# A change to a kernel

A Trainium2 kernel in Tile. Each change is traced through the code before it is run; then its result is given, and at the end why.

## The inputs

From the reference program:

~~~python
D_MODEL = 1024
BATCH = 1
SEQ = 1024
DEPTH = 1
CHUNK = 64
EPS = 1e-6
CONV_CH = D_MODEL
CONV_WIDTH = 31
SGU_CH = D_MODEL
SGU_GROUPS = 8
SGU_GROUP_CH = SGU_CH // SGU_GROUPS
SGU_BLOCK = 128
IN_WIDTH = 2 * CONV_CH + 2 * SGU_CH + 2 * D_MODEL
PEER_HEADS = 8
PEER_N_KEYS = 128
PEER_N_EXPERTS = PEER_N_KEYS * PEER_N_KEYS
PEER_TOPK = 16
PEER_D_KEY = 256
PEER_D_HALF = PEER_D_KEY // 2
PEER_TOKEN_BLOCK = 128
kernel_name = "hybrid_conv_sgu_peer_adaln_block"
_drawn_inputs = setup_inputs
def setup_inputs(seed: int = 0) -> dict:
    key = jax.random.key(seed)
    ks = jax.random.split(key, 24)
    f32 = jnp.float32
    L, D = DEPTH, D_MODEL
    def nrm(k, shape, scale):
        return jax.random.normal(k, shape, f32) * scale
    return {
        "x": nrm(ks[0], (BATCH, SEQ, D), 1.0),
        "c": nrm(ks[1], (BATCH, D), 1.0),
        "w_ada": nrm(ks[2], (L, D, 6 * D), 0.5 * D ** -0.5),
        "b_ada": nrm(ks[3], (L, 6 * D), 0.01),
        "g_norm1": 1.0 + nrm(ks[4], (L, D), 0.02),
        "w_in": nrm(ks[5], (L, D, IN_WIDTH), D ** -0.5),
        "conv_dw_w": nrm(ks[6], (L, CONV_WIDTH, CONV_CH), CONV_WIDTH ** -0.5),
        "conv_dw_b": nrm(ks[7], (L, CONV_CH), 0.01),
        "conv_ln_g": 1.0 + nrm(ks[8], (L, CONV_CH), 0.02),
        "conv_ln_b": nrm(ks[9], (L, CONV_CH), 0.01),
        "w_conv_out": nrm(ks[10], (L, CONV_CH, D), CONV_CH ** -0.5),
        "sgu_ln_g": 1.0 + nrm(ks[11], (L, SGU_CH), 0.02),
        "sgu_ln_b": nrm(ks[12], (L, SGU_CH), 0.01),
        "w_spatial": nrm(ks[13], (L, SGU_GROUPS, SGU_BLOCK, SGU_BLOCK), SGU_BLOCK ** -0.5),
        "b_spatial": 1.0 + nrm(ks[14], (L, SGU_GROUPS, SGU_BLOCK), 0.02),
        "w_sgu_out": nrm(ks[15], (L, SGU_CH, D), SGU_CH ** -0.5),
        "w_out": nrm(ks[16], (L, D, D), D ** -0.5),
        "g_norm2": 1.0 + nrm(ks[17], (L, D), 0.02),
        "w_query": nrm(ks[18], (L, D, PEER_HEADS * PEER_D_KEY), D ** -0.5),
        "sub_keys": nrm(ks[19], (L, PEER_HEADS, 2, PEER_N_KEYS, PEER_D_HALF), PEER_D_HALF ** -0.5),
        "expert_u": nrm(ks[20], (L, PEER_N_EXPERTS, D), D ** -0.5),
        "expert_v": nrm(ks[21], (L, PEER_N_EXPERTS, D), 1.0),
        "g_final": 1.0 + nrm(ks[22], (D,), 0.02),
    }
def setup_inputs(seed=0):
    import zlib
    import numpy as np
    out = dict(_drawn_inputs(seed))
    spreads = {}
    factors = {'g_norm1': 3.98,
     'conv_dw_b': 64.0,
     'conv_ln_g': 200.0,
     'conv_ln_b': 200.0,
     'sgu_ln_g': 99.017,
     'sgu_ln_b': 200.0,
     'b_spatial': 85.835,
     'g_final': 22.046,
     'g_norm2': 46.895}
    for name, (base, spread) in spreads.items():
        noise = np.random.default_rng([zlib.crc32(name.encode()), seed]).standard_normal(out[name].shape)
        drawn = base * np.exp(spread * noise) if base else spread * noise
        out[name] = jnp.asarray(drawn.astype(out[name].dtype))
    for name, factor in factors.items():
        out[name] = (out[name] * factor).astype(out[name].dtype)
    return out
~~~

## The kernel

This version passes the check below. Parts that the changes do not touch are left out, as marked.

~~~python
from contextlib import ExitStack
import concourse.bass as bass
import concourse.tile as tile
from concourse import mybir
from concourse.masks import make_identity
F32 = mybir.dt.float32
F32R = mybir.dt.float32r
BF16 = mybir.dt.bfloat16
I32 = mybir.dt.int32
U32 = mybir.dt.uint32
AF = mybir.ActivationFunctionType
OP = mybir.AluOpType
AX = mybir.AxisListType
P = 128
D = 1024
J = D // P
T = 1024
EPS = 1e-6
CW = 31
H = 8
K = 16
NEG = -3.0e38
NDT = 5
NA = T // P - NDT
# ... lines 25 to 31 stand in the diff
NST = 4
NRAW = 2
NSO = 2
NPG = 3
NOH = NDT - NDD
NTK = 4
GI = 4
PATTERN = "rpprp" * 2
PRE = 4
# ... lines 41 to 47 stand in the diff
def size(ap):
    n = 1
    for s in ap.shape[1:]:
        n *= s
    return n
class Plan:
    LAT = {"pe": 0.62, "dve": 0.15, "act": 0.2, "pool": 0.08, "dma": 0.9}
    def __init__(self, nc):
        self.nc = nc
        self.t = {"pe": 0.0, "dve": 0.0, "act": 0.0, "pool": 0.0, "dma": 0.0, "sp": 0.0}
        self.regs, self.rings = {}, {}
        self.bg, self.tasks, self.epoch = [], [], 0
        self.table = 0
        self.lead = LEAD
        self.late = False
    @property
    def now(self):
        return self.t["pe"]
    def _rec(self, ap):
        tl = ap.tensor
        r = self.regs.get(ap.name)
        if r is None:
            base = 0.0
            tag = getattr(tl, "tag", None)
            if tag is not None:
                ring = self.rings.setdefault(tag, [])
                ring.append(ap.name)
                nb = tl.tag_meta.bufs
                if len(ring) > nb:
                    o = self.regs[ring.pop(0)]
                    base = max([o[0]] + [t for d in o[1:] for t in d.values()])
# ... lines 79 to 81 left out
    def _span(ap):
        dims = list(ap.ap)
        if ap.tensor.shape[0] == P and dims[0][0] >= 1 and len(dims) > 1:
            dims = dims[1:]
            lo = ap.offset % max(1, ap.ap[0][0])
        else:
            lo = ap.offset
        return lo, lo + sum((c - 1) * s for s, c in dims) + 1
    def ready(self, ap, eng=None, write=False):
        base, w, r = self._rec(ap)
        lo, hi = self._span(ap)
        t = base
        for d in ((w, r) if write else (w,)):
            for (a, b, e), x in d.items():
                if x > t and a < hi and lo < b and not (e == eng and (write or e == "pe")):
                    t = x
        return t
    def op(self, eng, cost, outs, ins):
        t = self.t[eng]
        who = "dma" if eng == "sp" else eng
        for ap in ins:
            t = max(t, self.ready(ap, eng))
        for ap in outs:
            t = max(t, self.ready(ap, who, True))
        self.t[eng] = end = t + cost
        if eng == "sp":
            self.t["dma"] = end = max(end + 0.65, self.t["dma"]) + self.xfer
            eng = "dma"
        x = end + self.LAT[eng]
        for ap in ins:
            r = self._rec(ap)[2]
            r[self._span(ap) + (eng,)] = x
        for ap in outs:
            _, w, r = self._rec(ap)
            lo, hi = self._span(ap)
            for d in (w, r):
                for k in [k for k in d if lo <= k[0] and k[1] <= hi]:
                    del d[k]
            w[(lo, hi, eng)] = x
        return x
    def mm(self, ps, w, x, start, stop):
        n = size(x)
        self.nc.tensor.matmul(ps, w, x, start=start, stop=stop)
        if w.dtype == F32:
            c = n / 600 + 0.01
        elif w.dtype == BF16:
            c = max(n, 64) / 2400 + 0.064
        else:
            c = max(n, 256) / 2400 + 0.0135
        return self.op("pe", c, [ps], [w, x])
# ... lines 132 to 160 left out
    def act(self, out, a, func, accum_out=None, **kw):
        aps = [kw[k] for k in ("bias", "scale") if hasattr(kw.get(k), "tensor")]
# ... lines 163 to 167 left out
        load = sets.get(func, self.table) != self.table
        self.table = sets.get(func, self.table)
        return self.op("act", (size(out) + 235) / 1200 + 0.093 * len(aps) + 1.3 * load,
                       [out] + ([] if accum_out is None else [accum_out]), [a] + aps)
    def acopy(self, out, a):
        self.nc.scalar.copy(out, a)
        return self.op("act", (size(out) + 235) / 1200, [out], [a])
# ... lines 175 to 178 left out
    def split(self, hi, lo, x):
        yield self.ready(x)
        yield self.acopy(hi, x)
        yield self.sub(lo, x, hi.bitcast(F32))
# ... lines 183 to 201 left out
    def add(self, gen, urgent=False, free=False):
        g = [gen, 0.0, False, -1 if free else 0 if urgent else 1]
        self.bg.append(g)
        return g
    def task(self, gen):
        g = [gen, 0.0, True, self.epoch]
# ... lines 208 to 210 left out
    def step(self, g):
        if not self.alive(g) or g[0].gi_running:
            return
        r = next(g[0], "end")
        if r == "end":
# ... lines 216 to 218 left out
    def tick(self):
        go = True
        while go:
            go = False
            now = max(self.now, self.t["dve"])
            for g in list(self.tasks):
                if g[1] <= now:
                    go = True
                    self.step(g)
            for g in sorted(self.bg, key=lambda g: g[3]):
                if g[1] <= self.now and (g[3] < 0 or self.t["dve"] <= self.now + self.lead):
# ... lines 230 to 237 left out
    def drain(self, gs, also=()):
        while any(self.alive(g) for g in gs):
            before = dict(self.t)
# ... lines 241 to 245 left out
            if before == self.t:
# ... lines 247 to 251 left out
def build(ctx, tc, I, O):
    nc = tc.nc
    out = O["out"]
    pl = Plan(nc)
# ... lines 256 to 262 left out
    NCA = NDD * P // TC
# ... lines 264 to 267 left out
    e_d = dram.tile([NA, P, P], I32, name="e_d")
# ... lines 269 to 277 left out
    iorep = cst.tile([P, P, NTK], BF16, name="iorep")
    nc.gpsimd.iota(iorep, pattern=[[1, P], [0, NTK]], base=0, channel_multiplier=0,
                   allow_small_or_imprecise_dtypes=True)
    tok = cst.tile([P, NDD], F32, name="tok")
# ... lines 282 to 286 left out
    for t in range(1, NDD):
        nc.vector.tensor_scalar(tok[:, t:t + 1], tok[:, 0:1], float(t * P * P * P), None, op0=OP.add)
    stored = set()
    def route(rp, t, dst):
        vals = rp.tile([P, H, 2, K], F32, name="vals", tag="vals")
        idx = rp.tile([P, H, 2, K], U32, name="idx", tag="idx")
        def top16(*rows):
            for lo in (0, 8):
                o = slice(lo, lo + 8)
                for v, ix, x in rows:
                    nc.vector.max(out=v[:, o], in_=x)
                    pl._v([v[:, o]], [x], size(x))
                for v, ix, x in rows:
                    nc.vector.max_index(out=ix[:, o], in_max=v[:, o], in_values=x)
                    pl._v([ix[:, o]], [x, v[:, o]], size(x) + 72)
                if lo == 0:
                    for v, ix, x in rows:
# ... lines 304 to 306 left out
        def fetch(q):
            while (t, q) not in stored:
                yield pl.now + 1.0
# ... lines 310 to 312 left out
        yield from fetch(0)
        yield from fetch(1)
        for q in range(4):
# ... lines 316 to 321 left out
            if q < 2:
                yield from fetch(q + 2)
# ... lines 324 to 338 left out
        gate, i1f, i2f = dst
# ... lines 340 to 380 left out
        pl.tt(gate.rearrange("p (h k) -> p h k", h=H), s, z.unsqueeze(2).to_broadcast([P, H, K]), OP.mult)
    class Scatter:
        NQ = P // NTK
        def __init__(self, sb, psp):
            self.sb, self.psp = sb, psp
            self.routed, self.tiles, self.pgs, self.evacd = [], [], {}, 0
            self.so, self.made = [], 0
            self.gens = [pl.add(self.prepare(), free=True), pl.add(self.produce()),
                         pl.add(self.multiply(), free=True), pl.add(self.evacuate(), free=True)]
        def prepare(self):
            for t in range(NDD, NDT):
                while not self.routed or len(self.tiles) > 0:
                    yield pl.now + 0.5
                r = self.routed.pop(0)
                yield max(pl.ready(x) for x in r)
                gT = self.sb.tile([P, P], F32, name="gT", tag="gT")
                iB = self.sb.tile([P, 2, P], BF16, name="iB", tag="iB")
                gB = self.sb.tile([P, 3, P], BF16, name="gB", tag="gB")
                pg = self.psp.tile([P, 512], F32, name="pg", tag="pg")
                for a, x in enumerate(r):
                    pl.tr(pg[:, a * P:(a + 1) * P], x, ident)
                pl.acopy(gT, pg[:, 0:P])
                pl.acopy(iB.rearrange("p a b -> p (a b)"), pg[:, P:3 * P])
                yield pl.acopy(gB[:, 0, :], gT)
                for i in (1, 2):
                    yield pl.tt(gT, gT, gB[:, i - 1, :], OP.subtract)
                    yield pl.acopy(gB[:, i, :], gT)
                self.tiles.append((gB, iB))
        def onehots(self, n):
            gB, iB = self.tiles[0]
# ... lines 411 to 417 stand in the diff
            return o1, o2, gB[:, :, sl]
        def scaled(self, o1, o2, g):
            so = self.sb.tile([P, 3, P, NTK], BF16, name="so", tag="so", bufs=NSO)
            yield max(pl.ready(o1), pl.ready(so, None, True))
            shp = [P, 3, P, NTK]
            pl.tt(so, o1.unsqueeze(1).to_broadcast(shp), g.unsqueeze(2).to_broadcast(shp), OP.mult, 0.5)
            return o2, so
        def produce(self):
            n, last = 0, None
            while n < NOH * self.NQ or last:
                if last:
                    while self.so:
                        yield pl.now + 0.2
                    r = yield from self.scaled(*last)
                    self.so.append(r)
                    last = None
                    if n % self.NQ == 0:
                        self.tiles.pop(0)
                if self.tiles:
                    last = yield from self.onehots(n)
                    n += 1
                    self.made = n
                else:
                    yield pl.now + 0.3
        def multiply(self):
            for n in range(NOH * self.NQ):
                while not self.so or n - self.evacd > NPG - 1:
                    yield pl.now + 0.1
                o2, so = self.so.pop(0)
                pg = self.psp.tile([P, 512], F32, name="pg", tag="pg").rearrange("p (t i) -> p t i", t=NTK)
                yield max(pl.ready(so), pl.ready(pg, None, True))
                for v in range(NTK):
                    for a in range(3):
                        pl.mm(pg[:, v, :], o2[:, :, v], so[:, a, :, v], a == 0, a == 2)
                self.pgs[n] = pg
        def evacuate(self):
            nq = TC // NTK
            for n in range(NOH * self.NQ):
                ch, q = divmod(n + NDD * self.NQ, nq)
                if q == 0:
                    sts = [self.sb.tile([P, P // 4, TC], F32, name="st", tag="st", bufs=NST) for _ in range(4)]
                while n not in self.pgs:
                    yield pl.now + 0.2
                pg = self.pgs.pop(n)
                yield pl.ready(pg)
                for a, st in enumerate(sts):
                    dst = st[:, :, q * NTK:(q + 1) * NTK].rearrange("p i t -> p t i")
                    if q == 0:
                        yield pl.ready(dst, None, True)
                    pl.acopy(dst, pg[:, :, a * 32:(a + 1) * 32])
                    if q == nq - 1:
                        yield pl.ready(dst)
                        pl.store(g_b[ch - NCA][:, a * 32 * TC:(a + 1) * 32 * TC], st.rearrange("p i t -> p (i t)"))
                self.evacd = n + 1
    SYNC = mybir.DependencyInfo(mybir.DependencyClass.Sync, mybir.DependencyReason.DATA)
    zeroed, heads = [], []
    pad = cst.tile([P, 1], F32, name="pad")
    def zeros(zt):
        for c in range(NCA):
            for x in range(0, P * TC, ZN * ZW):
                yield max(pl.now, pl.t["dma"])
                pl.load(g_a[c][:, x:x + ZN * ZW].rearrange("p (a b) -> p a b", a=ZN),
                        zt.unsqueeze(1).to_broadcast([P, ZN, ZW]))
                yield pl.now + 4.0
        zeroed.append(1)
    def scatter(gate, at):
        while not zeroed:
            yield pl.now + 2.0
        yield max(pl.ready(at), pl.ready(gate))
        before = []
        for h in range(H):
            now = []
            for k in range(h * K, (h + 1) * K):
                nc.gpsimd.memset(pad, 0.0)
                i = nc.gpsimd.indirect_dma_start(
                    out=g_1, out_offset=bass.IndirectOffsetOnAxis(ap=at[:, k:k + 1], axis=0),
                    in_=gate[:, k:k + 1], in_offset=None, compute_op=OP.add).ins
                tc.declare_no_dep(i, group="sc", keep=before, reason="other tokens, or other experts")
# ... lines 496 to 502 stand in the diff
        heads.append(before)
    def fence():
        x = rp.tile([P, 1], F32, name="fence", tag="fence")
        i = nc.gpsimd.memset(x, 0.0).ins
        for hs in heads:
            for o in hs:
                tc.add_manual_dep(i, o.name, SYNC, reason="sums of gates")
        return i
    rp = ctx.enter_context(tc.tile_pool(name="rp", bufs=1))
    fctx = ExitStack()
    ap1 = fctx.enter_context(tc.tile_pool(name="ap1", bufs=1))
    ap = fctx.enter_context(tc.tile_pool(name="ap", bufs=1))
    fc = fctx.enter_context(tc.tile_pool(name="fc", bufs=1))
    wp = fctx.enter_context(tc.tile_pool(name="wp", bufs=2))
    tp = fctx.enter_context(tc.tile_pool(name="tp", bufs=4))
    sctx = ExitStack()
    gsb = sctx.enter_context(tc.tile_pool(name="gsb", bufs=1, side="right"))
    psp = fctx.enter_context(tc.tile_pool(name="psp", bufs=8 - NPG, space=bass.MemoryType.PSUM))
    pgp = sctx.enter_context(tc.tile_pool(name="pgp", bufs=NPG, side="right", space=bass.MemoryType.PSUM))
    def psum():
        return psp.tile([P, 512], F32, name="ps", tag="ps")
    def cload(name, shape):
        t_ = fc.tile(shape, F32, name=name)
        pl.load(t_, I[name])
        return t_
    def flat(w):
        return w.rearrange("p j c -> p (j c)")
    def weights():
# ... lines 531 to 534 left out
        yield from w_v()
        for b in range(len(BLOCKS)):
# ... lines 537 to 550 left out
            if b + 1 < len(BLOCKS):
                yield from w_v()
            for j in range(J):
                if b + 1 < len(BLOCKS):
                    yield "w_av", (j)
                    yield "w_ag", (j)
                yield "w_q", (2 * j)
                yield "w_q", (2 * j + 1)
    wsrc = weights()
    raws, ahead, los = [], [], {}
    def fetch_w():
        k = next(wsrc, None)
        if k is not None:
            raws.append((k, wp.tile([P, D], F32, name="raw", tag="raw", bufs=2)))
            pl.load(raws[-1][1], flat(I[k[0]][k[1]]))
    def fetch_lo():
        if raws and raws[0][0] in lo_d:
            k = raws[0][0]
            los[k] = wp.tile([P, D], F32R, name="wlo", tag="wlo", bufs=4)
            pl.load(los[k].bitcast(F32), lo_d[k])
    def split_w():
        if raws:
            hi = wp.tile([P, D], F32R, name="whi", tag="whi", bufs=3)
            k, raw = raws.pop(0)
            old = k in los
            lo = los.pop(k) if old else wp.tile([P, D], F32R, name="wlo", tag="wlo", bufs=4)
# ... lines 577 to 586 stand in the diff
                lo_d[k] = dram.tile([P, D], F32, name="lo_d_%s_%s" % (k[0], str(k[1]).strip("()").replace(", ", "_")))
                pl.load(lo_d[k], lo.bitcast(F32))
                fetch_lo()
            ahead.append((hi, lo, pl.task(work())))
            ahead[-1][2][3] = -1
    def next_w():
        hi, lo, g = ahead.pop(0)
        pl.drain([g])
        split_w()
        return hi, lo
    def mm3(ps, wh, wl, xh, xl, first, last):
        pl.mm(ps, wh, xh, first, False)
        pl.mm(ps, wh, xl, False, False)
        pl.mm(ps, wl, xh, False, last)
    ada_todo = []
    def product(xh, xl, N):
        wh, wl = next_w()
        pl.epoch += 1
        pl.flush(2)
        ps = psum()
        for j in range(J):
            js = slice(j * P, (j + 1) * P)
            mm3(ps[:, :N], wh[:, js], wl[:, js], xh[:, j, :N], xl[:, j, :N], j == 0, j == J - 1)
# ... lines 610 to 631 left out
    def ada(ch):
# ... lines 633 to 637 left out
        raw = []
        def fetch(jq):
            if jq < 4:
                raw.append(gsb.tile([P, 2, 512], F32, name="aw", tag="st", bufs=NST))
                pl.load(raw[jq], I["w_ada"][ch, jq])
        for jq in range(3):
            fetch(jq)
        for j in range(J):
            w = raw[j // 2]
# ... lines 647 to 676 left out
    held = []
    def to_T(xn, hi, lo, sl, ca, cb, spill=None):
        while len(held) > 1:
            yield max(pl.now, pl.t["dve"]) + 0.1
# ... lines 681 to 683 left out
        for b in range(2):
# ... lines 685 to 696 left out
            f = pl.acopy(hi[:, js, sl], nf[:, js, :])
# ... lines 698 to 700 left out
        f = pl.sub(lo[:, :, sl], nf, hi[:, :, sl].bitcast(F32))
# ... lines 702 to 707 left out
        yield pl.act(sq, x, AF.Square, accum_out=ss)
        r = tp.tile([P, 1], F32, name="rstd", tag="rstd", bufs=4)
        yield pl.act(r, ss, AF.Sqrt, bias=eps, scale=1.0 / D)
        yield pl.recip(r)
        yield pl.act(o, x, AF.Copy, scale=r)
    def mix_tables(j):
        w = tp.tile([P, P], F32, name="ws", tag="ws", bufs=2)
        pl.load(w, I["ws"][j])
        def mask():
            yield pl.ready(w)
            nc.vector.memset(w[64:128, 0:64], 0.0)
            pl._v([w], [], 64, 0.5)
        pl.task(mask())
        t_ = tp.tile([P, P], F32, name="tg", tag="tg", bufs=2)
        pl.load(t_, I["bs"][j:j + 1, :].partition_broadcast(P))
        return w, t_
# ... lines 724 to 732 left out
    def norm_in(t0, nt, k, res):
# ... lines 734 to 737 left out
        for t in range(nt):
            yield from norm_tile(xn[:, t, :], xn[:, t, :])
        while pieces:
            yield max(pl.now, pl.t["dve"]) + 0.5
        res.extend(pair(k))
        for t in range(nt):
            yield from to_T(xn[:, t, :], *res, slice(t * P, (t + 1) * P), 1, 0)
    def v_of(nh, nl, nt):
        v = ap1.tile([P, NM // P, D], F32, name="v", tag="act")
        for cb, pv in products_t(nh, nl, nt):
            for t in range(nt):
                pl.acopy(v[:, t, cb * 512:(cb + 1) * 512], pv[t])
# ... lines 750 to 766 left out
    def conv(zc, zs, done, N, free, res, k):
        npt = NPT if k > 1 else 0
        for j in range(J):
            while j not in zs:
                yield pl.now + 1.0
            yield pl.ready(zs[j])
            z = zs[j]
            dgs = []
            for i in range(CW - npt, CW):
                dgs.append(tp.tile([P, P], F32, name="dg", tag="dg", bufs=NPT))
                pl.act(dgs[-1], ident, AF.Copy, scale=cw[:, j, i:i + 1])
            odd = tp.tile([P, NM], F32, name="odd", tag="odd", bufs=1)
            accs = (zc[:, j, :N], odd[:, :N])
            pl.act(accs[0], z[:, 0:N], AF.Identity, bias=cols[:, 1, j:j + 1], scale=cw[:, j, 0:1])
            yield pl.act(accs[1], z[:, 1:1 + N], AF.Copy, scale=cw[:, j, 1:2])
            for i in range(2, CW - npt):
                acc = accs[i % 2]
                pl.stt(acc, z[:, i:i + N], cw[:, j, i:i + 1], acc, OP.mult, OP.add)
                if i % 2 == 0:
                    yield
            if npt:
                pt = psum()
                for n, dg in enumerate(dgs):
                    i = CW - npt + n
                    pl.mm(pt[:, :N], dg, z[:, i:i + N], n == 0, n == npt - 1)
            pl.ew(accs[0], accs[0], accs[1], OP.add)
            if npt:
                yield pl.ready(pt)
                pl.tt(accs[0], accs[0], pt[:, :N], OP.add)
            done.append(j)
        yield pl.ready(zc[:, J - 1, :N])
        ps = psum()
        for j in range(J):
            pl.mm(ps[:, :N], onesd, zc[:, j, :N], j == 0, j == J - 1)
        yield pl.ready(ps)
        for j in range(J):
            pl.tt(zc[:, j, :N], zc[:, j, :N], ps[:, :N], OP.subtract)
            if j % 2:
                yield
        pq = psum()
        lag = []
        for j in range(J + 2):
            if j < J:
                sq = small()
                pl.act(sq[:, :N], zc[:, j, :N], AF.Square)
                lag.append(sq)
                yield
            if j >= 2:
                sq = lag.pop(0)
                yield pl.ready(sq)
                pl.mm(pq[:, :N], onesd, sq[:, :N], j == 2, j == J + 1)
        rz = small()
        yield pl.act(rz[:, :N], pq[:, :N], AF.Sqrt, bias=eps)
        pl.recip(rz[:, :N])
        for j in range(J):
            pl.ew(zc[:, j, :N], zc[:, j, :N], rz[:, :N], OP.mult)
            pl.act(zc[:, j, :N], zc[:, j, :N], AF.Silu, bias=cols[:, 3, j:j + 1], scale=cols[:, 2, j:j + 1])
            yield
        while not free:
            yield pl.now + 1.0
        res.extend(pair(k))
        for j in range(J):
            yield from pl.split(res[0][:, j, :N], res[1][:, j, :N], zc[:, j, :N])
    class Conv:
        def __init__(self, b, nn):
            self.N, self.nn = BLOCKS[b][1] * P, nn
# ... lines 833 to 838 stand in the diff
            pg = product(*self.nn, N)
            sg = small()
            pl.act(sg[:, :N], pg[:, :N], AF.Sigmoid)
            def rest():
                yield max(pl.ready(sg), pl.ready(pv))
                while len(self.done) < j - NZ + 1:
                    pl.step(self.gen)
                z = tp.tile([P, CW - 1 + NM], F32, name="z", tag="z", bufs=NZ)
                pl.vcopy(z[:, :CW - 1], ztail[:, j, :])
                pl.tt(z[:, CW - 1:CW - 1 + N], pv[:, :N], sg[:, :N], OP.mult)
                pl.vcopy(ztail[:, j, :], z[:, N:N + CW - 1])
                self.zs[j] = z
            pl.task(rest())
    def front(b, nn, v, cv):
        t0, nt = BLOCKS[b]
        nxt = BLOCKS[b + 1] if b + 1 < len(BLOCKS) else None
        N = nt * P
        nh, nl = nn
        tk = lambda t: slice((t0 + t) * P, (t0 + t + 1) * P)
        gh, gl = pair(b + 1)
        pend = []
        def mix(j, pu, ws, tg):
            ps = psum()
            pm, pt = ps[:, :N], ps[:, 512 - P:]
            for t in range(nt):
                pl.mm(pm[:, t * P:(t + 1) * P], v[:, t, j * P:(j + 1) * P], ws, True, True)
            pl.mm(pt, ones, ws, True, True)
            pl.task(mixed(j, pu, pm, pt, tg))
        def mixed(j, pu, pm, pt, tg):
            yield max(pl.ready(pt), pl.ready(tg))
            pl.stt(tg, pt, cols[:, 5, j:j + 1], tg, OP.mult, OP.add)
            mx = small()
            pl.stt(mx[:, :N].rearrange("p (a b) -> p a b", a=nt), pm.rearrange("p (a b) -> p a b", a=nt),
                   cols[:, 4, j:j + 1], tg.unsqueeze(1).to_broadcast([P, nt, P]), OP.mult, OP.add)
            pl.tt(mx[:, :N], mx[:, :N], pu[:, :N], OP.mult)
# ... lines 874 to 888 stand in the diff
        def merge(m, py, sg):
            yield max(pl.ready(py), pl.ready(sg))
            pl.tt(mg[:, m, :N], py[:, :N], sg[:, :N], OP.mult)
        for m in range(J):
            pg = product(nh, nl, N)
            sg = small()
            pl.act(sg[:, :N], pg[:, :N], AF.Sigmoid)
            if m == 0:
                pl.flush()
            py = product(gh, gl, N)
            pl.task(merge(m, py, sg))
        pl.flush(1)
        cv.free.append(1)
        sga = big("sga")
        for m in range(J):
            pg = product(nh, nl, N)
            pl.act(sga[:, m, :N], pg[:, :N], AF.Sigmoid)
        pl.drain([cv.gen])
        yh, yl = cv.out
        mh, ml = pair(b)
        def merge2(m, py):
            sg = small()
# ... lines 911 to 913 left out
            yield from pl.split(mh[:, m, :N], ml[:, m, :N], mg[:, m, :N])
# ... lines 915 to 939 left out
        def n2_T(t):
            yield pl.ready(h1[:, t, :])
            pl.load(h1_d[tk(t), :], h1[:, t, :])
            yield from norm_tile(h1[:, t, :], xn[:, t, :])
            pl.drain(ada_todo[:2])
            yield from to_T(xn[:, t, :], n2h, n2l, slice(t * P, (t + 1) * P), 3, 2,
                            n2t_d[:, :, tk(t)] if t0 + t < NDT else None)
        def n2_rows(t):
            while held:
                yield max(pl.now, pl.t["dve"]) + 0.1
# ... lines 950 to 961 left out
        def rows():
            for t in range(max(0, NDT - t0), nt):
                yield from n2_rows(t)
# ... lines 965 to 977 left out
        rg = pl.add(rows(), True)
        if nxt:
            pl.drain([rg])
# ... lines 981 to 983 left out
        def scores(q4, a, qT, sk):
# ... lines 985 to 987 left out
            def store():
                yield pl.ready(ps)
                so = tp.tile([P, NM // P, P], F32, name="so", tag="so", bufs=2)
                yield pl.acopy(so[:, :nt, :], ps[:, :N].rearrange("p (t k) -> p t k", t=nt))
# ... lines 992 to 996 left out
        for q4 in range(4):
            sk = tp.tile([P, 4, P], F32, name="sk", tag="acc", bufs=3)
            pl.load(sk, I["sk"][q4])
            for a in range(4):
# ... lines 1001 to 1006 left out
                pl.acopy(qT[:, :N], pq[:, :N])
                last.append((q4, a, qT, sk))
        pl.late = not nxt
        scores(*last.pop())
        pl.flush()
        pl.late = False
# ... lines 1013 to 1037 left out
    for ch in range(4):
# ... lines 1039 to 1052 left out
        pl.acopy(row[0:1, :], ps[0:1, :])
        for a in range(4):
            pl.mm(pm[:, ch * 4 + a:ch * 4 + a + 1], row[0:1, a * P:(a + 1) * P], ones[0:1, 0:1], True, True)
    pieces.clear()
    for i in range(2):
        pl.tt(mcol[:, i, :], pm[:, i * J:(i + 1) * J], cols[:, 7 + i, :], OP.add)
    pl.stt(mcol[:, 1, :], mcol[:, 1, :], 1.0, cols[:, 0, :], OP.add, OP.mult)
    pl.drain([ng])
    v = v_of(*nn, BLOCKS[0][1])
    def rest_of_ada(i, chs):
        while any(pl.alive(g) for g in ada_todo[:i]):
            yield pl.now + 1.0
        for ch in chs:
            yield from ada(ch)
    for i, chs in enumerate(((4, 5), (6, 7, 8, 9), (10, 11))):
        ada_todo.append(pl.add(rest_of_ada(i, chs)))
    sct = Scatter(gsb, pgp)
    scs = []
    def routes():
        for t in range(T // P):
            while t >= NDD and len(sct.routed) > 1 or len(heads) < min(t, NDD) - 3:
                yield pl.now + 1.0
            while t >= NDT and sct.made < NOH * sct.NQ:
# ... lines 1076 to 1084 stand in the diff
            elif t < NDT:
                sct.routed.append(r)
            else:
                e = rp.tile([P, P], I32, name="e", tag="s")
                pl.stt(e, i1f, float(P), i2f, OP.mult, OP.add)
                pl.load(e_d[t - NDT], e)
                pl.load(ga_d[t - NDT], gate)
                routed.append(t - NDT)
    routed = []
    cv = None
    zt = fc.tile([P, ZW], F32, name="zt")
    nc.gpsimd.memset(zt, 0.0)
    pl.add(zeros(zt), free=True)
    rg = pl.add(routes(), True)
    for b, blk in enumerate(BLOCKS):
        nn, v, cv = front(b, nn, v, cv)
    fctx.close()
    pl.lead = DLEAD
    def final(pool, tmp, sq, y, t):
        g2 = tmp()
        pl.load(g2, rows_d[1:2, :].partition_broadcast(P))
        yield pl.ready(g2)
        pl.tt(y, y, g2, OP.mult)
        h = tmp()
        pl.load(h, h1_d[t * P:(t + 1) * P, :])
        yield from final2(pool, sq, y, h, None, t, tmp)
    def final2(pool, sq, y, h, gf, t, tmp=None):
        yield pl.ready(h)
        f = pl.tt(y, y, h, OP.add)
        if gf is None:
            gf = tmp()
            pl.load(gf, I["gf"][0:1, :].partition_broadcast(P))
        ss = pool.tile([P, 1], F32, name="fss", tag="fss", bufs=4)
        yield f
        yield pl.act(sq(), y, AF.Square, accum_out=ss)
        r = pool.tile([P, 1], F32, name="rstd", tag="rstd", bufs=4)
        yield pl.act(r, ss, AF.Sqrt, bias=eps, scale=1.0 / D)
        pl.recip(r)
        yield max(pl.ready(r), pl.ready(gf))
        pl.stt(y, y, r, gf, OP.mult, OP.mult)
        pl.load(out[t * P:(t + 1) * P, :], y)
    dctx = ExitStack()
    dq1 = dctx.enter_context(tc.tile_pool(name="dq1", bufs=1))
    dq = dctx.enter_context(tc.tile_pool(name="dq", bufs=1))
    dp = dctx.enter_context(tc.tile_pool(name="dp", bufs=1))
# ... lines 1130 to 1137 left out
    class Rows:
        def __init__(self):
            self.order = row_order()
            self.raw, self.two, self.queue = {}, {}, []
            self.fetch()
        def fetch(self):
            k = next(self.order, None)
            if k is not None:
                self.raw[k] = dq1.tile([P, D], F32, name="raw", tag="raw", bufs=NRAW)
                x, i = k
                pl.load(self.raw[k], flat(I["uT"][i]) if x == "u" else I["v"][i * P:(i + 1) * P, :])
        def split(self, x, i):
# ... lines 1150 to 1152 left out
            hi = (dq1 if x == "u" else dp).tile([P, D], F32R, name=x + "h", tag=x + "h", bufs=nb)
            lo = (dq if x == "u" else dp).tile([P, D], F32R, name=x + "l", tag=x + "l", bufs=nb)
            while (x, i) not in self.raw:
                pl.drain([self.two[self.queue[0][1]][2]])
            raw = self.raw.pop((x, i))
            e = [False, (x, i)]
            self.queue.append(e)
            def work():
                yield from pl.split(hi, lo, raw)
# ... lines 1162 to 1165 left out
            self.two[x, i] = hi, lo, pl.task(work())
        def get(self, x, i):
            hi, lo, g = self.two[x, i]
            pl.drain([g])
            return hi, lo
    fences = []
    def load_g(q):
        gts = []
        for hf in range(2):
            gt = dp.tile([P, NCH // 2, GI * TC], F32, name="gt", tag="gt", bufs=4)
            for g_, c0, c1 in ((g_a, 0, NCA), (g_b, NCA, NCH)):
                lo, hi = max(c0, hf * NCH // 2), min(c1, (hf + 1) * NCH // 2)
                if lo < hi:
                    pl.load(gt[:, lo - hf * NCH // 2:hi - hf * NCH // 2, :],
                            g_[lo - c0:hi - c0, :, q * GI * TC:(q + 1) * GI * TC].rearrange("c p x -> p c x"))
# ... lines 1181 to 1184 left out
    def gathers():
        keep = dctx.enter_context(tc.tile_pool(name="keep", bufs=1))
        ra = [(keep.tile([P, P], I32, name=f"e{a}"), keep.tile([P, P], F32, name=f"ga{a}"),
# ... lines 1188 to 1192 left out
        def finish(y, a):
            yield from final(ga, tmp, sq, y, NDT + a)
            ended.add(a)
        dots = sums = 0
        def further():
            nonlocal dots, sums
            while len(known) < len(routed):
# ... lines 1200 to 1206 left out
                order.append((a, 0, dots % P))
                dots += 1
            elif ok:
                order.append((b, 1, sums % P))
                sums += 1
            else:
                return False
            return True
        rows = {}
        def issue():
            n = len(order) - 1
            a, ph, k = order[n]
            w = ga.tile([P, D], F32, name="w", tag="w", bufs=NGB)
            nc.gpsimd.indirect_dma_start(out=w, out_offset=None, in_=I["v" if ph else "u"],
                                         in_offset=bass.IndirectOffsetOnAxis(ap=ra[a][0][:, k:k + 1], axis=0))
            pl.gathered(w, ra[a][0])
            rows[n] = w
        def tmp():
            if len(order) < 2 * NA * P:
                return ga.tile([P, D], F32, name="ft", tag="ft")
            return ga.tile([P, D], F32, name="ft", tag="w", bufs=NGB)
        def sq():
            return ga.tile([P, D], BF16, name="scr", tag="scr")
        n2 = ya = None
        for n in range(2 * NA * P):
            while len(order) < n + NGB and further():
                issue()
            while len(order) <= n:
                yield pl.now + 0.5
                if further():
                    issue()
            a, ph, k = order[n]
            w = rows.pop(n)
            ready = pl.ready(w)
            e, gate, aa = ra[a]
            if ph == 0 and k == 0:
                n2 = ga.tile([P, D], F32, name="n2", tag="n2")
                pl.load(n2, n2_d[a * P:(a + 1) * P, :])
                ready = max(ready, pl.ready(n2))
            yield ready
            if ph == 0:
                pl.stt(sq(), w, 1.0, n2, OP.mult, OP.mult, accum_out=aa[:, k:k + 1])
            elif k == 0:
                ya = ga.tile([P, D], F32, name="ya", tag="n2" if a == NA - 1 else "ya")
                pl.ts(ya, w, aa[:, 0:1], None, OP.mult)
            else:
                pl.stt(ya, w, aa[:, k:k + 1], ya, OP.mult, OP.add)
            if k == P - 1:
                if ph == 0:
                    yield pl.ready(aa)
                    yield pl.act(aa, aa, AF.Gelu_apprx_tanh)
                    pl.tt(aa, aa, gate, OP.mult)
# ... lines 1259 to 1263 left out
        nfs.append(dq1.tile([P, NB], F32, name="nfr", tag=tag, bufs=4))
# ... lines 1265 to 1281 left out
    def scattered():
        pl.drain(sct.gens, [rg])
        while len(heads) < NDD:
            gs = [g for g in (rg, *scs) if pl.alive(g)]
# ... lines 1286 to 1299 left out
    def u_piece(s, b, uh, ul, ge=None):
# ... lines 1301 to 1319 left out
        def gated():
# ... lines 1321 to 1323 left out
            while gts[b] is None:
                yield max(pl.now, pl.t["dve"]) + 0.3
# ... lines 1326 to 1328 left out
            yield from pl.split(hh[:, bs], hl[:, bs], ge)
# ... lines 1330 to 1334 left out
    def u_row(s):
        hs_[s] = (dq1.tile([P, NB], F32R, name="hh", tag="hh", bufs=4),
                  dq1.tile([P, NB], F32R, name="hl", tag="hl", bufs=4), [])
        return rows_.get("u", s)
    def add_y(x, ps, first):
        yield pl.ready(ps)
        if first:
# ... lines 1342 to 1344 left out
    def v_unit(pr_, x):
# ... lines 1346 to 1353 left out
        for ii in range(2):
            h_, l_, _ = hs_[2 * pr_ + ii]
            vh, vl = rows_.get("v", 2 * pr_ + ii)
# ... lines 1357 to 1363 left out
        if pr_ == P // 2 - 1:
            left[t] -= 1
            if left[t] == 0:
                ends.append(pl.task(end(t, [g for g in adds if pl.alive(g)])))
    left, ends, last = [2] * NDT, [], {}
    def final_loads():
        for k, src in (("g2", rows_d[1:2, :]), ("gf", I["gf"][0:1, :])):
            last[k] = dq1.tile([P, D], F32, name=k, tag="raw", bufs=NRAW)
# ... lines 1372 to 1376 left out
    def end(t, gs):
        while any(pl.alive(g) for g in gs):
            yield max(pl.now, pl.t["dve"]) + 0.1
# ... lines 1380 to 1382 left out
        yield max(pl.ready(a) for a in srcs + [last["g2"]])
# ... lines 1384 to 1386 left out
        yield from final2(dp, lambda: dq1.tile([P, D], BF16, name="fsq", tag="hl", bufs=4), y,
                          last["h"][:, t, :], last["gf"], t)
    def first_rows():
        ges = [None, None]
        for _ in range(2):
            x = dp.tile([P, D], F32, name="gex", tag="vl", bufs=4)
            ges += [x[:, i * PIECE:(i + 1) * PIECE] for i in range(3)]
        for s in range(PRE):
            uh, ul = u_row(s)
            if s + 1 < PRE:
                rows_.split("u", s + 1)
            if s < 2:
                rows_.split("v", s)
            for b in range(2):
                u_piece(s, b, uh, ul, ges.pop(0))
        while evacs:
            evacs.pop(0)()
        scattered()
        pl.drain(hs_[0][2] + hs_[1][2])
        for hf in range(2):
            for x in halves[hf]:
                v_unit(0, x)
            if hf == 0:
                pl.drain(hs_[2][2])
                rows_.split("v", 2)
                rows_.split("u", 4)
        pl.drain(hs_[3][2])
        rows_.split("v", 3)
    first_rows()
    for s in range(PRE, P + 2):
        if s == P:
            final_loads()
        pr_ = s // 2 - 1
        if s % 2 == 0:
            for ii in range(2):
                pl.drain(hs_[2 * pr_ + ii][2])
        vu = halves[s % 2]
        if s < P:
            uh, ul = u_row(s)
            rows_.split("u", s + 1)
            rows_.split("v", s)
            if s % GI == GI - 2 and s + 2 < P:
                g_all.append(load_g(s // GI + 1))
        cut = (len(vu) + 1) // 2
        for b, xs in enumerate((vu[:cut], vu[cut:])):
            if s < P:
                u_piece(s, b, uh, ul)
            for x in xs:
                v_unit(pr_, x)
    pl.drain(adds)
    pl.drain(ends)
    while pl.bg:
        pl.drain(list(pl.bg))
    dctx.close()
def layout(inputs):
    import numpy as np
    f = {k: np.ascontiguousarray(np.asarray(v)) for k, v in inputs.items()}
    def mt(w):
        return w.reshape(J, P, w.shape[1] // P, P).transpose(2, 1, 0, 3)
    def rt(w):
        return w.reshape(4, 2, P, w.shape[1] // 512, 512).transpose(3, 0, 2, 1, 4)
    def col(x):
        return x.reshape(J, P).T
    wi = f["w_in"][0]
    u, v = f["expert_u"][0], f["expert_v"][0]
    a = {
        "x": f["x"][0],
        "cT": col(f["c"][0]),
        "w_ada": rt(f["w_ada"][0]),
        "b_ada": f["b_ada"][0].reshape(12, 512),
        "cols": np.stack([col(f[n][0]) for n in ("g_norm1", "conv_dw_b", "conv_ln_g", "conv_ln_b",
                                                 "sgu_ln_g", "sgu_ln_b", "g_norm2")]
                         + [col(f["b_ada"][0][i * D:(i + 1) * D]) for i in range(2)], 1),
        "g2": f["g_norm2"][0].reshape(2, 512),
        "gf": f["g_final"].reshape(1, D),
        "cw": f["conv_dw_w"][0].reshape(CW, J, P).transpose(2, 1, 0),
        "ws": f["w_spatial"][0].transpose(0, 2, 1),
        "bs": f["b_spatial"][0],
# ... lines 1465 to 1473 left out
    return {k: np.ascontiguousarray(x) for k, x in a.items()}
def kernel(**inputs):
    import concourse.bacc as bacc
    from concourse.bass_utils import run_bass_kernel_spmd
    nc = bacc.Bacc("TRN2", target_bir_lowering=False, num_devices=1)
    arrays = layout(inputs)
    aps = {k: nc.dram_tensor(f"in_{k}", a.shape, mybir.dt.from_np(a.dtype), kind="ExternalInput").ap()
           for k, a in arrays.items()}
# ... lines 1482 to 1484 left out
    r = run_bass_kernel_spmd(nc, [{f"in_{k}": a for k, a in arrays.items()}], core_ids=[0])
    return r.results[0]["out_0"].reshape(1, T, D)
~~~

## The check

Each version is built for the chip and then run in the instruction-level simulator with its race detector on. The run must end, and the outputs must be finite and agree with the reference within bounds. A version can fail by a data race, a semaphore race, a deadlock, NaN or inf, wrong values, a read of memory that it has not written, or a refusal by the build. The simulator fills memory that was never written with NaN and refuses most reads of bytes that still belong to an earlier tile. Tile gives a tile its slot at its first write; tiles of one tag take their slots in the order in which the code first writes them, while other ready work may be reordered; a deadlock over slots is found when the kernel is built.

## Change 1, to the kernel above

~~~diff
--- before.py
+++ after.py
@@ -25,7 +25,7 @@
 NB = NDT * P
 PIECE = NB // 2
 BLOCKS = [(0,3),(3,2),(5,3)]
-NDD = 3
+NDD = 2
 TC = 32
 NCH = NB // TC
 ZW, ZN = 128, 16
@@ -41,7 +41,7 @@
 NK = 6
 NGB = 6
 NZ = 4
-NPT = 4
+NPT = 0
 LEAD = 1.0
 DLEAD = 0.3
 DLAG = 1.0
@@ -411,7 +411,7 @@
             q = n % self.NQ
             sl = slice(q * NTK, (q + 1) * NTK)
             o1 = self.sb.tile([P, P, NTK], BF16, name="o1", tag="o1", bufs=2)
-            o2 = self.sb.tile([P, P, NTK], BF16, name="o2", tag="o2", bufs=2)
+            o2 = self.sb.tile([P, P, NTK], BF16, name="o2", tag="o2", bufs=3)
             yield max([pl.ready(x, None, True) for x in (o1, o2)] + [pl.ready(iB), pl.ready(gB)])
             for a, o in enumerate((o1, o2)):
                 pl.tt(o, iorep, iB[:, a, sl].unsqueeze(1).to_broadcast([P, P, NTK]), OP.is_equal, 0.5)
@@ -496,7 +496,7 @@
                 for o in before:
                     tc.add_manual_dep(i, o.name, SYNC, reason="sums of gates")
                 tc.add_to_no_dep_group("sc", i)
-                pl.op("pool", 1.9, [], [gate, at])
+                pl.op("pool", 2.1, [], [gate, at])
                 now.append(i)
             before = now
             yield max(pl.now, pl.t["pool"] - 30.0)
@@ -577,10 +577,10 @@
             def work():
                 if old:
                     yield pl.ready(raw)
-                    f = pl.acopy(hi, raw)
+                    yield pl.acopy(hi, raw)
                     fetch_w()
                     fetch_lo()
-                    yield max(f, pl.ready(lo))
+                    yield pl.ready(lo)
                     return
                 yield from pl.split(hi, lo, raw)
                 fetch_w()
@@ -833,6 +833,7 @@
             self.zs, self.done, self.free, self.out = {}, [], [], []
             self.zc = big("zc")
             self.gen = pl.add(conv(self.zc, self.zs, self.done, self.N, self.free, self.out, b + 1), True)
+            self.gen[3] = 0.5
         def glu(self, j):
             N = self.N
             pv = product(*self.nn, N)
@@ -874,15 +875,17 @@
             yield from pl.split(gh[:, j, :N], gl[:, j, :N], mx[:, :N])
         if b == 0:
             cv = Conv(b, nn)
+        tabs = mix_tables(0)
         for j in range(J):
             if b == 0:
                 cv.glu(j)
-            tabs = mix_tables(j)
             pu = product(nh, nl, N)
             pend.append((j, pu) + tabs)
             if len(pend) > 1:
                 pl.flush(1)
                 mix(*pend.pop(0))
+            if j + 1 < J:
+                tabs = mix_tables(j + 1)
         pl.flush(1)
         mix(*pend.pop(0))
         mg = big("act")
@@ -1076,9 +1079,10 @@
                 yield max(pl.now, pl.t["dve"]) + 1.0
             gate, i1f, i2f = r = [rp.tile([P, P], F32, name=n, tag=n, bufs=4 if n == "gate" else 2)
                                   for n in ("gate", "i1f", "i2f")]
+            rg[3] = 0.5 if t else 0
             yield from route(rp, t, r)
             if t < NDD:
-                at = gsb.tile([P, P], I32, name="at", tag="at", bufs=4)
+                at = gsb.tile([P, P], I32, name="at", tag="at", bufs=2)
                 pl.stt(i1f, i2f, float(P), i1f, OP.mult, OP.add)
                 pl.ts(at, i1f, float(TC), tok[:, t:t + 1], OP.mult, OP.add)
                 scs.append(pl.add(scatter(gate, at), free=True))
~~~

### Trace

1. The hunks in order.
- `NDD` 3 to 2: `NOH = NDT - NDD` goes 2 to 3, `NCA = NDD * P // TC` goes 12 to 8, `tok` becomes [128, 2]; it touches `g_a`, `g_b`, `routes`, `Scatter` and `load_g`.
- `NPT` 4 to 0: the `dg` tiles and the PSUM tile `pt` in `conv`.
- `o2` bufs 2 to 3 in `gsb`.
- Pool cost 1.9 to 2.1 in the planner.
- `work` in `split_w`: a yield moves ahead of `fetch_w()`; tags `raw`, `whi`, `wlo`.
- `self.gen[3] = 0.5`: priority of `conv`.
- `mix_tables` is called one trip earlier; tags `ws`, `tg`, both `bufs=2`.
- `rg[3] = 0.5 if t else 0`: priority of `routes`.
- `at` bufs 4 to 2.

2. `NDD = 2`, counts. `NB = 640`, `TC = 32`, so `NCH = 20`. `NQ = 128 // 4 = 32` and `nq = 32 // 4 = 8`. `evacuate` runs n = 0..95 with `divmod(n + NDD * self.NQ, nq)`. For n = 0: ch = 8, q = 0, `g_b[0]`. For n = 47: ch = 13, q = 7, `g_b[5]`. For n = 95: ch = 19, q = 7, `g_b[11]`. That covers the 12 chunks `NCH - NCA`. `prepare` takes t = 2, 3, 4, and `routes` appends to `sct.routed` for the same three t. In `load_g`, hf = 0 reads `g_a` chunks 0..7 into `gt[:, 0:8]` and `g_b` 0..1 into `gt[:, 8:10]`; hf = 1 skips `g_a` (lo 10, hi 8) and reads `g_b` 2..11. Every chunk read has a writer: `zeros` plus `scatter`, or `evacuate`. The allocation of `g_a` and `g_b` and the fence lines of `load_g` are left out.

3. `NPT = 0`. `npt` is 0 for every k, `range(31, 31)` is empty, so `bufs=NPT` never executes and `pt` is never named. Taps 0 and 1 come from the two activations, and `range(2, 31)` covers taps 2..30. All 31 taps are summed, and `pl.ew` joins both accumulators. The waits removed are those on `pt` alone.

4. `o2` and `at` space. `o2` gains 128 × 4 × 2 = 1024 bytes per partition; `at` loses 2 × 512 = 1024 bytes; `dg` frees 4 × 512 = 2048 bytes in `tp`. The net is a shrink. Only t = 0 and 1 make an `at` tile, which fills two slots with no reuse.

5. `split_w`. Before, `fetch_w()` followed `pl.acopy(hi, raw)` directly; now a yield lies between. The copy that reads `raw` is still traced before the load into the next `raw` tile, and `next_w` drains the task before `split_w()` pops `raws` again. `hi` is written by the same line under the same name, so the data flow is unchanged.

6. Cost and priorities. These shift when generators step. `rg` is bound by `rg = pl.add(routes(), True)` before the generator first runs, and `front` has its own local `rg`. `sorted(..., key=lambda g: g[3])` accepts 0.5. Slower `conv` stepping is covered by `while len(self.done) < j - NZ + 1: pl.step(self.gen)` and `pl.drain([cv.gen])`.

7. The moved `mix_tables`: do two slots still hold? Each call loads `w` (tag `ws`) and `t_` (tag `tg`) at once, so the load is the first write and takes the slot. Readers: `ws` is read by the matmuls in `mix`; `tg` is rewritten and read only in the task `mixed`, by `pl.stt(tg, pt, ..., tg, ...)` and the broadcast into `mx`.
- Before the loop: ws0, tg0 loaded.
- j = 0: `product`, pend = [0], no `mix`; ws1, tg1 loaded. Both slots of each tag are taken.
- j = 1: `product`, `pl.flush(1)`, `mix(0)` traces the matmuls on ws0 and registers `mixed(0)`; then ws2, tg2 are loaded.
- j = 4: `mix(3)`, then ws5, tg5.
- j = 7: `mix(6)`, no further load; `mix(7)` follows the loop.
ws(j+1) is written after all readers of ws(j-1) are traced, which closes that tag.

8. The tag `tg` is tighter. `mixed(j-1)` opens with `yield max(pl.ready(pt), pl.ready(tg))`, so its two `stt` lines are traced later than the load of tg(j+1). In the old code tg(j+1) was also loaded before `mixed(j-1)` was flushed, at the top of trip j+1, with at most `cv.glu` between; for b ≥ 1 there is no `glu`, and the top of trip j+1 directly follows the end of trip j. The sequence `mix(j-1)`, `mix_tables(j+1)`, `product` is therefore instruction for instruction the same for blocks 1 and 2. That alone does not settle it, so the wait is followed: tg(j+1) needs the slot of tg(j-1), released after `mixed(j-1)`. That task needs `pt`, `pm` and `pu`, whose matmuls precede the load, plus a `small()` tile. Tile releases a tile after all its accessors, so the load waits rather than overwrites.

9. Block 0 differs: `mix_tables(j+1)` now precedes `cv.glu(j+1)`. Can the waiting tg load block something that `mixed(j-1)` needs? Behind it on the load queue come, among others, `raw` fetches for later products, and later `ws` tiles. `mixed(j-1)` reads none of these. On VectorE its neighbours include `mask` (memset on ws(j+1), loaded ahead of tg(j+1), freed by matmuls already issued), `rest` of `glu`, `conv` taps and the subtracts of the weight splits in `split_w`. `glu(j+1)` begins with `product`, which runs `pl.epoch += 1; pl.flush(2)`; the second product there advances the epoch again, so `mixed(j-1)` is traced before `rest(j+1)` is registered, on the reading that `flush` drains older epochs. The body of `flush` is left out. The weights for the first product were fetched before the tg load. No cycle shows in the printed lines.

10. Is the mask traced before use? `mask` for table j+1 is registered at the end of trip j; `mix(j+1)` runs in trip j+2 after a `product` and `pl.flush(1)`. That is an epoch equal to or earlier than the old one, so the memset of `w[64:128, 0:64]` precedes the matmuls. For j = 0 the call stands before `glu(0)`, earlier still.

11. Longer scatter phase. `routes` holds t ≥ 5 until `sct.made` reaches 96, and `produce` raises `made` to 96 from three tiles. The `aw` tiles share tag `st` with four slots in both versions; with t = 2 now going to `Scatter`, `evacuate` may begin nearer to `ada`. t = 2 lies in block 0, and `n2_T` there runs `pl.drain(ada_todo[:2])`, but chunks 10 and 11 can still be open. Scores are stored several phases later, and `ada_todo[2]` starts once the first two end, so overlap looks unlikely; lines 633 to 637 are left out.

12. Weighing. No fault is certain on any schedule. The possible ones are a slot deadlock on `st` or `tg` from the shifted trace order, then unseen shapes of `g_a` and `g_b`. The riskiest new access is the early load of tg(j+1) in block 0; `pl.mm(pt, ones, ws, True, True)` in `mix` stands ahead of it, so the `pt` that `mixed` needs does not wait on that load. The forecast is a pass.

Verdict before the run: it passes the check (chance of passing: 70 in 100).

### Result

The version passed the check. It also gave the right result on a Trainium2 chip.

## Why change 1 passed

A near version deadlocked:

~~~text
DeadlockException: Deadlock detected!
Tile o2_13057 (needed by I-13059, InstTensorTensor from kernel.py::141) is waiting for a slot of tag 'o2' (without tag= or offset=, a tile's tag is its name) of pool 'gsb' (bufs=2); all of that tag's slots are held by o2_13014, o2_13040.
If the tiles on a line above must be live at the same time, raise bufs= for their tag or give some of them another tag.
  line 1500, in kernel: with tile.TileContext(nc) as tc, ExitStack() as ctx:
~~~

From that version to this one (the hunks that bear on the fault; 10 others are left out):

~~~diff
--- before.py
+++ after.py
@@ -42,5 +42,5 @@
 NGB = 6
 NZ = 4
-NPT = 4
+NPT = 0
 LEAD = 1.0
 DLEAD = 0.3
@@ -415,5 +412,5 @@
             sl = slice(q * NTK, (q + 1) * NTK)
             o1 = self.sb.tile([P, P, NTK], BF16, name="o1", tag="o1", bufs=2)
-            o2 = self.sb.tile([P, P, NTK], BF16, name="o2", tag="o2", bufs=2)
+            o2 = self.sb.tile([P, P, NTK], BF16, name="o2", tag="o2", bufs=3)
             yield max([pl.ready(x, None, True) for x in (o1, o2)] + [pl.ready(iB), pl.ready(gB)])
             for a, o in enumerate((o1, o2)):
~~~

The tightest place is tag `o2`, where three tiles can be live at once. `multiply` runs `o2, so = self.so.pop(0)` and then yields on `pl.ready(pg, None, True)` before it traces the matmuls that read tile n. In that gap `self.so` is empty, so `produce` passes `while self.so`, appends n+1, and `onehots` writes n+2. A fourth tile needs n+1 popped, which comes after the matmuls of n. So `bufs=3` covers the code's maximum.

The rule comes from the message: a tag needs as many slots as it has tiles that must be live at the same time. With `bufs=2`, o2_13057 waited while o2_13014 and o2_13040 held both slots. I-13059 is likely the `OP.is_equal` write. The message does not name the rest of the cycle; likely the matmuls that free a slot depended on work traced after that write.

The passing kernel has the same `bufs=2`. No printed line holds the count to two there: `pl.ready(x, None, True)` sees only readers already traced. The planner's timing likely protected it, and that timing has since shifted. `NPT` and ten hunks not printed here also differ between the near version and this one. No run shown changes the `o2` line alone.

The trace in hindsight. The forecast was right. Its reasons missed the deciding risk: step 4 treated `o2` as space alone and never counted live tiles, and step 12 ranked the `tg` load riskiest. Steps 2, 3 and 7 to 10 carried the verdict.

Step 3 is false in "waits removed are those on `pt` alone": the matmuls' waits on `dg` and `z` go too. The counts of steps 2 and 4 hold.

Step 8 says that in the old code tg(j+1) was also loaded before `mixed(j-1)` was flushed, with at most `cv.glu` between. For block 0 this contradicts step 9: on step 9's reading of `flush`, the two products of the old `cv.glu(j + 1)` trace `mixed(j-1)` before that load. The early load is therefore new in block 0.

Steps 9 and 10 rested on the left-out `flush`, step 2 on unseen allocations, step 11 on a guess. The pass settles the doubts on `st`, `tg`, `g_a` and `g_b` for this version; the code order of `mix`, `mix_tables` and `product` in blocks 1 and 2 is the passing kernel's, though the planner may step `mixed` at other times.

To carry over. When a change shifts the stepping of generators that hand tiles through a list, count for each tag the tiles written whose last reader is not yet traced, including one popped ahead of a yield, and compare the count with `bufs`.
